# A change to a kernel

A Trainium2 kernel in raw Bass. Each change is traced through the code before it is run; then its result is given, and at the end why.

## The inputs

From the reference program:

~~~python
D_MODEL = 1024
BATCH = 1
SEQ = 256
DEPTH = 1
HEAD_DIM = 64
DSA_GROUPS = ((128, 1), (512, 4), (2048, 16))
DSA_HEADS_PER_GROUP = 4
DSA_HEADS = DSA_HEADS_PER_GROUP * len(DSA_GROUPS)
MOBA_HEADS = 8
MOBA_BLOCK = 256
MOBA_TOPK = 3
MOBA_Q_CHUNK = 64
D_FF = ((8 * D_MODEL // 3 + 127) // 128) * 128
DSA_WIDTH = DSA_HEADS * HEAD_DIM
MOBA_WIDTH = MOBA_HEADS * HEAD_DIM
DSA_OUT = DSA_HEADS_PER_GROUP * HEAD_DIM
IN_WIDTH = 3 * DSA_WIDTH + 3 * MOBA_WIDTH + 2 * D_MODEL
EPS = 1e-6
NEG = -1e30
f32 = jnp.float32
DEPTH_2 = 2
N_Q_A = 16
N_KV_A = 2
GROUP_A = N_Q_A // N_KV_A
WINDOW = 128
BLOCK = 128
N_H_B = 16
ROT_DIM = HEAD_DIM // 4
ROPE_THETA = 500000.0
D_FF_2 = -(-8 * D_MODEL // (3 * 256)) * 256
N_MIXERS = 2
N_A = (DEPTH_2 + 1) // 2
N_B = DEPTH_2 // 2
QKV_A = (N_Q_A + 2 * N_KV_A) * HEAD_DIM
QKV_B = 3 * N_H_B * HEAD_DIM
_drawn_inputs = setup_inputs
def setup_inputs(seed=0):
    out = dict(first_inputs(seed))
    for name, value in second_inputs(seed + 1).items():
        if name != "x":
            out[name + "_2"] = value
    return out
def setup_inputs(seed=0):
    import zlib
    import numpy as np
    out = dict(_drawn_inputs(seed))
    spreads = {}
    factors = {'norm_ffn1': 5.695,
     'norm_mix': 6.612,
     'norm_ffn2': 7.26,
     'norm_final': 2.768,
     'ada_b_2': 3.764,
     'norm1_g_2': 4.204,
     'q_norm_a_2': 8.0,
     'k_norm_a_2': 8.0,
     'sinks_a_2': 32.297,
     'norm2_g_2': 6.08}
    for name, (base, spread) in spreads.items():
        noise = np.random.default_rng([zlib.crc32(name.encode()), seed]).standard_normal(out[name].shape)
        drawn = base * np.exp(spread * noise) if base else spread * noise
        out[name] = __import__('jax').numpy.asarray(drawn.astype(out[name].dtype))
    for name, factor in factors.items():
        out[name] = (out[name] * factor).astype(out[name].dtype)
    return out
~~~

## The kernel

This version passes the check below. Parts that the changes do not touch are left out, as marked.

~~~python
from contextlib import ExitStack
import numpy as np
import concourse.bass as bass
from concourse import mybir
P = 128
S = 256
D = 1024
KD = D // P
FF = 2816
KF = FF // P
HD = 64
EPS = 1e-6
# ... lines 13 to 26 left out
TURNS = 3
# ... lines 28 to 62 left out
MIX3_OUTS = [(w, i) for i in range(KD) for w in ("k3", "v3", "q3")]
# ... lines 64 to 80 left out
LAST = {o: i for i, (o, k) in enumerate(TILES)}
# ... lines 82 to 105 left out
for _name, _n in (("g_ffn1", 8), ("g_mix", 8), ("g_ffn2", 8), ("g_fin", 8), ("n1", 16), ("n2", 16), ("adab", 96),
                  ("gq", 1), ("gqp", 1), ("gk", 1), ("gkp", 1), ("sink", 16)):
    VEC[_name] = (sum(n for _, n in VEC.values()), _n)
NVEC = sum(n for _, n in VEC.values())
CON = {}
for _name, _n in (("ident", P), ("ones", P), ("perm", P), ("tri", P), ("dmask", 3 * P), ("mask2", S), ("blk", 2),
                  ("invf", 1), ("dist", 4 * S)):
    CON[_name] = (sum(n for _, n in CON.values()), _n)
NCON = sum(n for _, n in CON.values())
def constants():
# ... lines 116 to 120 left out
    put("ident", i == j)
    put("ones", np.ones((P, P)))
# ... lines 123 to 128 left out
    put("tri", i > j)
# ... lines 130 to 177 left out
def two_blocks(nc: bass.Bass, x_in, stream, ada, con_in, c_in, pos_in, out):
    with ExitStack() as ctx:
        def sb(name, shape, dt=F32, scope=ctx):
            return scope.enter_context(nc.sbuf_tensor(name, shape, dt))
# ... lines 182 to 208 left out
        ps = ctx.enter_context(nc.psum_tensor("ps", [P, 8, 512], F32))
# ... lines 210 to 238 left out
        with ExitStack() as scope:
# ... lines 240 to 244 left out
            qt2 = sb("qt2", [P, TURNS, 4, S], F32, scope)
            s2 = sb("s2", [P, 4, 2, 2 + 3 * P], F32, scope)
            pT2 = sb("pT2", [P, 2, 2, 3 * P], F32, scope)
# ... lines 248 to 252 left out
            stk = sb("stk", [P, 32], F32, scope)
            nsink = sb("nsink", [P, 16], F32, scope)
            dgk = sb("dgk", [P, 2, S], F32, scope)
        with ExitStack() as scope:
            k3 = sb("k3", [P, 2, 2, S], F32, scope)
            q3 = sb("q3", [P, 2, 2, S], F32, scope)
            vt3 = sb("vt3", [P, 2, 2, S], F32, scope)
# ... lines 260 to 266 stand in the diff
        raw_in = [sem(f"raw_in{i}") for i in range(RAW)]
        first_in = [sem(f"first_in{i}") for i in range(2)]
        x_part = [sem(f"x_part{i}") for i in range(len(X_PARTS) - 1)]
        cond_in, pos_in_sem, ident_in, con_rest, stored = (sem(n) for n in ("cond_in", "pos_in", "ident_in", "con_rest", "stored"))
        hi_done, lo_done, gemm, ada_done = (sem(n) for n in ("hi_done", "lo_done", "gemm", "ada_done"))
        h_hi, h_lo, x_new, sq_done, ss_done = (sem(n) for n in ("h_hi", "h_lo", "x_new", "sq_done", "ss_done"))
        rs_sum, rs_var, rs_exp, rb_done, rf_exp, rf_done, rt_sum, rt_done, t_done = (
# ... lines 274 to 284 left out
        nsink_ok, sink2, s2_done, low2, exp2, norm2, t2_done, pT2_ok, pv2_done, o2_hi, o2_lo = (
            sem(n) for n in ("nsink_ok", "sink2", "s2_done", "low2", "exp2", "norm2", "t2_done", "pT2_ok", "pv2_done", "o2_hi", "o2_lo"))
        plain3, shifted3, vT3_done, v3_ok, z3_done, zm3, ln3, sp3, zr_hi, zr_lo, c3_done, d3, exp3, pv3_done, o3_hi, o3_lo, tri_ok = (
            sem(n) for n in ("plain3", "shifted3", "vT3_done", "v3_ok", "z3_done", "zm3", "ln3", "sp3", "zr_hi", "zr_lo", "c3_done", "d3", "exp3",
                             "pv3_done", "o3_hi", "o3_lo", "tri_ok"))
# ... lines 290 to 295 left out
        def k(name, i=0, n=None):
            n = CON[name][1] if n is None else n
            return con[:, CON[name][0] + i:CON[name][0] + i + n]
# ... lines 299 to 382 left out
        def _(e):
            at = [0]
            def tiles(upto, begin, operand):
                while at[0] < upto:
# ... lines 387 to 393 left out
                    if o[0] in PAIRED:
                        wh, wl = (ring(w, c, j * P, (j + 2) * P) for w in (whi, wlo))
                        for tt in range(2):
                            b, x_hi, x_lo = bank[:, tt * S:tt * S + S], r_hi[:, tt * P:tt * P + P], r_lo[:, tt * P:tt * P + P]
                            e.matmul(b, x_hi, wh, start=kt == 0 and tt == 0, stop=False, skip_group_check=True)
                            if j == 0 and tt == 0:
                                e.wait_ge(lo_done, c + 2)
                            e.matmul(b, x_hi, wl, start=False, stop=False, skip_group_check=True)
                            mm = e.matmul(b, x_lo, wh, start=False, stop=kt == KD - 1, skip_group_check=True)
                        at[0] = i + 2
                    else:
                        wh, wl = (ring(w, c, j * P, (j + 1) * P) for w in (whi, wlo))
                        shared = o[0] in ("wo2", "wo3") and o[1] % 2 == 1
                        e.matmul(bank, wh, r_hi, start=i == FIRST[o] and not shared, stop=False, skip_group_check=True)
                        e.matmul(bank, wh, r_lo, start=False, stop=False, skip_group_check=True)
                        if j == 0 or i == CH // 2 and c == 0:
                            e.wait_ge(lo_done, c + 2 if i else 1)
                        mm = e.matmul(bank, wl, r_hi, start=False, stop=i == LAST[o], skip_group_check=True)
                        at[0] = i + 1
                    if at[0] - 1 in MARKS:
                        mm.then_inc(gemm, 1)
# ... lines 415 to 425 left out
            def sums(s):
# ... lines 427 to 430 left out
                for i in range(n):
                    mm = e.matmul(bank[:, i * S:(i + 1) * S], k("ones"), ss[i][:], start=True, stop=True, skip_group_check=True)
                mm.then_inc(rs_sum, 1)
                e.wait_ge(rs_sum, s + 1)
            def root_columns():
                e.wait_ge(rb_done, 2)
                for tt in range(2):
                    mm = e.matmul(ps[:, 7, tt:tt + 1], Rb[:, tt * P:(tt + 1) * P], k("ident", 0, 1), start=True, stop=True, skip_group_check=True)
                mm.then_inc(rt_sum, 1)
# ... lines 440 to 485 left out
            def turn(dst, src, n):
                for j in range(n):
                    mm = e.transpose(dst[:, j * P:(j + 1) * P], src(j), k("ident"))
                return mm
            def times_values(pT, value, first, last):
                bank = ps[:, 7, :]
                for tt, cols in enumerate((slice(0, S), slice(P, S))):
                    for hh in range(2):
                        mm = e.matmul(bank[HD * hh:HD * hh + HD, cols], value(tt, hh), pT(hh)[:, S * tt:S + P * tt],
                                      start=first and tt == 0, stop=last and tt == 1, skip_group_check=True)
                return mm
            def mix1():
# ... lines 498 to 511 left out
                def upto(tick, tile=0):
                    tiles(c0 + tick * CH + tile, begin, operand)
                def scores(q, jp, hh):
                    half = slice(HD * hh, HD * hh + HD)
                    e.wait_ge(scaled1, SCALED1[("qa", 4 + jp)])
                    if q:
                        e.wait_ge(low1, 2 * q)
                    for tt in range(2):
                        for g in range(3):
                            i = 2 * g + jp
                            dst = ps[:, 3, g * P:(g + 1) * P] if tt == 0 else ps[:, 4 + g // 2, g % 2 * S:g % 2 * S + S]
                            mm = e.matmul(dst, q1[half, i, P * tt:P * tt + P], k1[half, i, 0:P + P * tt], start=True, stop=True,
                                          skip_group_check=True)
                    mm.then_inc(s1_done, 1)
                def pair_scores(p):
# ... lines 527 to 529 left out
                    for part in range(2):
                        for hh in range(2):
                            half = slice(HD * hh, HD * hh + HD)
                            mm = e.matmul(ps[:, 3 + hh, P * part:P + 2 * P * part], q1[half, i, P * part:P * part + P], k1[half, i, 0:P + P * part],
                                          start=True, stop=True, skip_group_check=True)
                    mm.then_inc(s1_done, 1)
                def keys_first(n, src):
                    if n:
                        e.wait_ge(pT1_ok, n)
                    turn(ps[:, 6, :], lambda j: src[:, j * P:(j + 1) * P], 3).then_inc(t1_done, 1)
                def outputs(no, i, turned, first, last):
                    e.wait_ge(pT1_ok, turned)
                    times_values(lambda hh: pT1[:, hh, :], lambda tt, hh: v1[:, tt, i * P + HD * hh:i * P + HD * hh + HD], first,
                                 last).then_inc(pv1_done, 1)
                def turns(jp, tick):
                    upto(tick)
# ... lines 546 to 549 left out
                    for g in range(3):
                        for hh in range(2):
                            u = 2 * g + hh
                            upto(tick + u // 4, u % 4 * 2)
                            if g and hh == 0:
                                outputs(3 * jp + g - 1, 2 * g - 2 + jp, 6 * jp + u, g == 1, False)
                            keys_first(6 * jp + u, sA[:, hh, g, :])
                    upto(tick + 1, 4)
                    outputs(3 * jp + 2, 4 + jp, 6 * jp + 6, False, True)
                upto(0, SUM_AT[1])
                sums(1)
                upto(5)
                root_columns()
                for q, (tick, jp, hh) in enumerate(SETS):
                    upto(tick)
                    scores(q, jp, hh)
                    if hh == 1:
                        turns(jp, tick + 3)
                for tick, p in PAIRS:
                    upto(tick)
                    pair_scores(p)
                    if p:
                        pair_turns(p - 1, upto, keys_first, outputs, tick, 3)
                pair_turns(3, upto, keys_first, outputs, 39, 6)
                upto(46)
            def pair_turns(p, upto, keys_first, outputs, tick, tile):
                upto(tick, tile)
# ... lines 577 to 579 left out
                for hh in range(2):
                    upto(tick, tile + 2 * hh)
                    keys_first(12 + 2 * p + hh, sA[:, hh, p % 2, :])
                upto(tick, tile + 4)
                outputs(6 + p, 6 + p, 12 + 2 * p + 2, True, True)
# ... lines 585 to 629 left out
            def mix2():
# ... lines 631 to 646 left out
                products = heads_product(3, o2hi, o2lo, o2_hi, o2_lo, free)
                def upto(tick, tile=0):
                    tiles(c0 + min(tick * CH + tile, 10 * CH), begin, operand)
                    if tick >= 10:
                        tiles(c0 + tick * CH + tile, *products)
                def turn_queries(n, w1, w2):
                    e.wait_ge(shifted2, 1 + 2 * n + 2 if n else 2)
                    if n == 2:
                        e.wait_ge(kT2_ok, 1)
                    elif n:
                        e.wait_ge(du2, n)
                    bank = ps[:, 2, :]
                    e.matmul(bank[:, 0:S], k("perm"), w1, start=True, stop=True, skip_group_check=True)
                    for tt in range(2):
                        mm = e.matmul(bank[:, S + 2 * tt:S + 2 * tt + 2], w2[:, tt * P:(tt + 1) * P], k("blk"), start=True, stop=True,
                                      skip_group_check=True)
                    mm.then_inc(x2_done, 1)
                def key_roots():
                    e.wait_ge(dgk_ok, 1)
                    e.wait_ge(du2, 2)
                    for hh in range(2):
                        mm = e.matmul(ps[HD * hh:HD * hh + HD, 2, 0:S], k("ones", 0, HD), dgk[:, hh, :], start=True, stop=True,
                                      skip_group_check=True)
                    mm.then_inc(kb2_done, 1)
                def scores(i):
                    e.wait_ge(f2, i + 2)
                    if i == 0:
                        e.wait_ge(kT2_ok, 1)
                        e.wait_ge(plain2, 5)
                    else:
                        e.wait_ge(low2, 4 * i)
                    for part in range(2):
                        for hh in range(2):
                            half = slice(HD * hh, HD * hh + HD)
# ... lines 681 to 695 stand in the diff
                        e.wait_ge(o2_lo, i)
                    else:
                        e.wait_ge(v2_ok, 1)
                    times_values(lambda hh: pT2[:, i % 2, hh, :], lambda tt, hh: v2[:, tt, HD * hh:HD * hh + HD], True, True).then_inc(pv2_done, 1)
                upto(0, SUM_AT[3])
                sums(3)
                upto(4)
                turn_queries(0, kt2[:, 1, :], kt2[:, 2, :])
                upto(4, 2)
                e.wait_ge(shifted2, 3)
# ... lines 706 to 728 stand in the diff
                operand = normed(5, S + 2)
                def begin(o, new):
                    n = MIX3_OUTS.index(o)
                    if new and n < 3:
                        e.wait_ge(x_new, 4 * KD + n + 1)
                    if new and n >= 5:
                        e.wait_ge(plain3, {5: 2, 6: 0, 7: 1}.get(n, n - 3) + 1)
                    return ps[:, mix3_bank(o), 0:S + 2]
                def free(m):
                    if m < 6:
                        e.wait_ge(plain3, 22 + m // 2)
                    else:
                        e.wait_ge(zm3, 16)
                products = heads_product(5, o3hi, o3lo, o3_hi, o3_lo, free)
                def upto(tick, tile=0):
                    tiles(c0 + min(tick * CH + tile, 24 * CH), begin, operand)
                    if tick >= 24:
# ... lines 746 to 754 stand in the diff
                    if i:
                        e.wait_ge(zm3, 2 * i)
                    for part in range(2):
                        for hh in range(2):
                            half = slice(HD * hh, HD * hh + HD)
                            mm = e.matmul(ps[:, 3 + hh, S * part:S + P * part], k3[half, b, 1, P * part:P * part + P], q3[half, b, 1, P * part:S],
                                          start=True, stop=True, skip_group_check=True)
                    mm.then_inc(z3_done, 1)
                def behind(i):
                    for hh in range(2):
                        n, c = 2 * (i % 2) + hh, ps[:, 5 + hh, :]
                        e.wait_ge(zr_lo, 2 * i + hh + 1)
                        if i == 0 and hh == 0:
                            e.wait_ge(tri_ok, 1)
                            e.wait_ge(plain3, 5)
# ... lines 770 to 797 stand in the diff
                mm = e.matmul(ps[:, 7, 0:S], Rb[:, 0:P], Rb[:], start=True, stop=True, skip_group_check=True)
            mm.then_inc(warmed, 1)
            ffn(0)
            down(0)
            mix1()
            up()
            wout()
# ... lines 805 to 813 left out
        def _(e):
            at = [1]
            def lo(upto):
                while at[0] < len(SEQ) and (SEQ[at[0]][0] == "a" or SEQ[at[0]][1] <= upto):
# ... lines 818 to 847 left out
            def rows_anew(s, part):
                e.wait_ge(rb_done, s + 1)
                a, b = part * KD // 2, (part + 1) * KD // 2
# ... lines 851 to 986 left out
            def rope_angles():
# ... lines 988 to 1003 left out
                for part in (c1, c2, c3):
                    then(e.scalar_tensor_tensor(b, c, -part, b, ALU.mult, ALU.add))
# ... lines 1006 to 1015 left out
            def mix1():
# ... lines 1017 to 1076 left out
                def heads_lo(n):
                    e.wait_ge(y1_hi, n + 1)
                    e.tensor_tensor(y1lo[:, n, :], ps[:, 7, 0:S], y1hi[:, n, :].bitcast(F32), ALU.subtract).then_inc(y1_lo, 1)
# ... lines 1080 to 1083 left out
                for t in range(46):
# ... lines 1085 to 1094 left out
                    for q, (tick, jp, hh) in enumerate(SETS):
# ... lines 1096 to 1099 left out
                        if hh and t == tick + 5:
                            heads_lo(jp)
                    for tick, p in PAIRS:
                        if t == tick + 3:
                            heads_lo(2 + p)
# ... lines 1105 to 1144 left out
            def mix2():
                c0 = C0["mix2"]
                e.tensor_scalar(nsink[:], v("sink", 0, 16), -1.0, None, ALU.mult).then_inc(nsink_ok, 1)
                def plain(o, dst, bias):
# ... lines 1149 to 1153 left out
                    e.tensor_tensor(dst, bank[:, 0:S], Rb[:], ALU.mult).then_inc(plain2, 1)
# ... lines 1155 to 1164 left out
                def key_roots():
                    e.wait_ge(r2_ok, 1)
                    for hh in range(2):
                        for tt in range(2):
                            g = e.tensor_scalar(dgk[:, hh, tt * P:(tt + 1) * P], k("ident"), stk[:, 2 * tt + hh:2 * tt + hh + 1], None, ALU.mult)
                    g.then_inc(dgk_ok, 1)
# ... lines 1171 to 1174 left out
                def softened(i):
# ... lines 1176 to 1179 left out
                    for hh in range(2):
                        for tt in range(2):
                            s = s2[:, b, hh, (1 if tt == 0 else 2 + P):(1 + P if tt == 0 else 2 + 3 * P)]
# ... lines 1183 to 1185 left out
                def normed(i):
# ... lines 1187 to 1190 left out
                    for hh in range(2):
                        e.wait_ge(v_step.sem, v_step.n - 1 + hh)
                        for tt in range(2):
                            s = s2[:, b, hh, (1 if tt == 0 else 2 + P):(1 + P if tt == 0 else 2 + 3 * P)]
                            t = e.tensor_scalar(s, s, mx2[:, b, hh, 4 + tt:5 + tt], None, ALU.mult)
                    t.then_inc(norm2, 1)
                def heads_lo(i):
                    e.wait_ge(o2_hi, i + 1)
                    e.tensor_tensor(o2lo[:, i, :], ps[:, 7, 0:S], o2hi[:, i, :].bitcast(F32), ALU.subtract).then_inc(o2_lo, 1)
                for t in range(1, 18):
# ... lines 1201 to 1215 left out
                    if t == 4:
                        roots(0, stk, None)
                        key_roots()
                    if 0 <= t - 7 < KD:
                        normed(t - 7)
                    if t - 10 in WO2_AT:
                        residuals(3, WO2_AT[t - 10], c0 + t + 3)
# ... lines 1223 to 1233 stand in the diff
                    if t == 12:
                        modulate(1)
                    if t == 14:
                        shift_lo(1)
                for ms in ((2, 3), (4, 5), (6, 7)):
                    residuals(3, ms, c0 + 20)
                lo(c0 + 21)
            def mix3():
                c0 = C0["mix3"]
                def plain(o):
# ... lines 1244 to 1249 left out
                    if i > 1:
                        if w[0] == "v":
                            e.wait_ge(vT3_done, i - 1)
# ... lines 1253 to 1256 left out
                    e.tensor_tensor((k3, q3, vt3)[j][:, b, 0, :], bank[:, 0:S], Rb[:], ALU.mult).then_inc(plain3, 1)
                def masked(i):
# ... lines 1259 to 1261 left out
                    for hh in range(2):
                        e.tensor_tensor(z3[:, 2 * (i % 2) + hh, 0, :], ps[:, 3 + hh, 0:3 * P], k("dmask"), ALU.add).then_inc(zm3, 1)
                def softplus(i):
                    for hh in range(2):
                        z = z3[:, 2 * (i % 2) + hh]
                        e.wait_ge(ln3, 2 * i + hh + 1)
                        e.scalar_tensor_tensor(z[:, 2, :], z[:, 0, :], 0.0, z[:, 1, :], ALU.max, ALU.add).then_inc(sp3, 1)
                    for hh in range(2):
                        z = z3[:, 2 * (i % 2) + hh]
                        v_step.mark(e.scalar_tensor_tensor(z[:, 3, :], z[:, 0, :], 0.0, z[:, 1, :], ALU.min, ALU.subtract))
                def low_part(i):
                    for hh in range(2):
                        n = 2 * (i % 2) + hh
                        e.wait_ge(zr_hi, 2 * i + hh + 1)
                        e.tensor_tensor(zr3[:, n, 1, :], z3[:, n, 2, :], zr3[:, n, 0, :].bitcast(F32), ALU.subtract).then_inc(zr_lo, 1)
                def logs(i):
                    for hh in range(2):
                        z = z3[:, 2 * (i % 2) + hh]
                        e.wait_ge(c3_done, 2 * i + hh + 1)
                        e.tensor_tensor(z[:, 1, :], z[:, 3, :], ps[:, 5 + hh, 0:3 * P], ALU.subtract).then_inc(d3, 1)
                def heads_lo(i):
                    e.wait_ge(o3_hi, i + 1)
                    e.tensor_tensor(o3lo[:, i, :], ps[:, 7, 0:S], o3hi[:, i, :].bitcast(F32), ALU.subtract).then_inc(o3_lo, 1)
                for t in range(1, 32):
                    i, phase = divmod(t - 1, 3)
# ... lines 1287 to 1289 left out
                    if t == 3:
                        for w in ("k3", "v3", "q3"):
                            plain((w, 0))
                    elif t > 3 and i < KD:
                        plain((("k3", "v3", "q3")[phase], i))
                    if t - 24 in WO2_AT:
                        residuals(5, WO2_AT[t - 24], c0 + t + 3)
                    if phase == 1 and 0 < i <= KD:
# ... lines 1298 to 1311 stand in the diff
                        shift_lo(3)
                for ms in ((2, 3), (4, 5), (6, 7)):
                    residuals(5, ms, c0 + 34)
                lo(c0 + 35)
            e.memset(Rb[:], 0.0).then_inc(zeroed, 1)
            v_step.mark(e.memset(shift[:], 0.0))
            e.wait_ge(x_part[0], 16)
# ... lines 1319 to 1338 left out
        def _(e):
            at = [1]
            def hi(upto):
                while at[0] < len(SEQ) and (SEQ[at[0]][0] == "a" or SEQ[at[0]][1] <= upto):
# ... lines 1343 to 1345 left out
                    if kind == "w":
# ... lines 1347 to 1349 left out
                        e.activation(ring(whi, n), raw[:, s % RAW, :], ACT.Copy).then_inc(hi_done, 1)
            def first_hi(i):
# ... lines 1352 to 1354 left out
                e.activation(ring(whi, 0)[:, a], raw[:, 0, a], ACT.Copy).then_inc(hi_done, 1)
            def exp_ln_table():
                e.add_instruction(mybir.InstLoadActFuncSet(name=nc.get_next_instruction_name(), act_func_set_id=EXP_LN_SET))
            def operand_hi(s, m):
# ... lines 1359 to 1362 left out
                e.activation(hhi[:, m, 0:S], x[:, m, :], ACT.Copy, scale=gain(s, m)).then_inc(h_hi, 1)
            def rows_hi(s, c, per, part):
                for m in range(part * KD // 2, (part + 1) * KD // 2):
# ... lines 1366 to 1368 left out
            def squares(s, m):
                for i in range(SQUARES[s]):
                    if m >= 3:
                        e.wait_ge(ss_done, sum_no(s, m - 2, i))
                    dst = ss[i][:] if m == 0 else sq[i][:, m % 2, :]
                    e.activation(dst, x[:, m, :], ACT.Square, scale=v("g_fin", m) if i else 1.0).then_inc(sq_done, 1)
# ... lines 1375 to 1391 left out
            def shift_hi(j):
# ... lines 1393 to 1395 left out
                e.activation(hhi[:, :, S:S + 2], shift[:, layer, half, :, :], ACT.Copy).then_inc(sh_hi, 1)
# ... lines 1397 to 1405 left out
            def hidden_hi(n, f):
                e.wait_ge(hid_f, n * KF + f + 1)
                e.activation(hidhi[:, f, :], hidf[:, f % 3, :], ACT.Copy).then_inc(hid_hi, 1)
# ... lines 1409 to 1452 left out
            def mix1():
                c0 = C0["mix1"]
                def values(i, o):
                    e.wait_ge(gemm, END[o])
                    if i == 0:
                        e.wait_ge(rt_done, 1)
                    bank = ps[:, mix1_bank(o), :]
                    for tt in range(2):
                        t = e.activation(v1[:, tt, i * P:(i + 2) * P], bank[:, tt * S:tt * S + S], ACT.Copy, scale=rtok[:, tt:tt + 1])
                    t.then_inc(valued1, 1)
                def exps(q, hh):
                    s, mx = sA[:, hh], st1[:, hh, :]
                    for tt in range(2):
                        e.wait_ge(low1, 2 * q + tt + 1)
                        e.activation(s[:, :, tokens(tt)], s[:, :, tokens(tt)], ACT.Exp, bias=mx[:, 4 + tt:5 + tt], scale=-1.0,
                                     accum_out=mx[:, 6 + tt:7 + tt]).then_inc(exp1, 1)
# ... lines 1469 to 1474 left out
                def turned(n):
                    e.wait_ge(t1_done, n + 1)
                    if n > 1:
                        e.wait_ge(pv1_done, n // 2)
                    e.activation(pT1[:, n % 2, :], ps[:, 6, 0:3 * P], ACT.Copy).then_inc(pT1_ok, 1)
                def heads_hi(n, product):
                    e.wait_ge(pv1_done, product)
                    e.activation(y1hi[:, n, :], ps[:, 7, 0:S], ACT.Copy).then_inc(y1_hi, 1)
                for t in range(46):
                    if t == 2:
                        estimate(1)
                    if t in (8, 10, 12):
                        values(t - 8, ("va", t - 8))
                    if t == 21:
                        values(6, ("vb", 0))
                    if t == 27:
                        values(8, ("vb", 2))
                    for q, (tick, jp, hh) in enumerate(SETS):
                        if hh and t == tick + 3:
                            for n in range(4):
                                turned(6 * jp + n)
                        if hh and t == tick + 4:
                            for n in range(4, 6):
                                turned(6 * jp + n)
                            heads_hi(jp, 3 * jp + 3)
                    hi(c0 + t + 4)
                    for q, (tick, jp, hh) in enumerate(SETS):
                        if t == tick:
                            exps(q, hh)
                    for tick, p in PAIRS:
                        if t == tick + 2:
                            turned(12 + 2 * p)
                            turned(12 + 2 * p + 1)
                    for tick, p in PAIRS:
                        if t == tick:
                            pair_exps(p)
                        if t == tick + 2:
                            heads_hi(2 + p, 6 + p + 1)
# ... lines 1513 to 1517 left out
            def up():
                c0 = C0["up"]
                def merged_hi(m):
                    e.wait_ge(mg_sum, m + 1)
                    e.activation(mghi[:, m, :], mg[:, m % 2, 0, :], ACT.Copy).then_inc(mg_hi, 1)
# ... lines 1523 to 1543 left out
            def mix2():
# ... lines 1545 to 1553 left out
                    e.wait_ge(a_step.sem, a_step.n)
                    e.activation(st[:, 8:12], st[:, 4:8], ACT.Exp, scale=-0.5).then_inc(exp2r, 1)
                def exps(i):
                    b = i % 4
                    for hh in range(2):
                        for tt in range(2):
                            e.wait_ge(low2, 4 * i + 2 * hh + tt + 1)
# ... lines 1561 to 1571 stand in the diff
                for t in range(1, 18):
                    if t == 2:
                        estimate(3)
                    if t == 12:
                        closing_estimate()
                    if t == 3:
                        shifted(1, kt2[:, 1, :], kt2[:, 2, :], kt2[:, 0, :], stk[:, 30:31])
                        shifted(2, vt2[:, 1, :], None, vt2[:, 0, :], stk[:, 31:32])
                    if 0 <= t - 3 < KD:
                        i = t - 3
                        if i >= TURNS:
                            e.wait_ge(f2, i - TURNS + 2)
                        shifted(i + 3, qt2[:, i % TURNS, 0, :], qt2[:, i % TURNS, 1, :], q2[:, i, :], st2[:, i, 30:31])
                    if t == 4:
                        estimate_roots(0, stk)
                        e.wait_ge(vT2_done, 1)
                        e.activation(v2[:], ps[:, 6, 0:S].rearrange("p (t f) -> p t f", t=2), ACT.Copy).then_inc(v2_ok, 1)
# ... lines 1589 to 1602 stand in the diff
                        operands(4, WO2_AT[t - 10])
                for ms in ((2, 3), (4, 5), (6, 7)):
                    operands(4, ms)
# ... lines 1606 to 1612 stand in the diff
                    e.wait_ge(plain3, MIX3_OUTS.index((w, i)) + 1)
                    e.activation(buf[:, b, 1, :], buf[:, b, 0, :], ACT.Identity, bias=st3[:, b, j:j + 1],
                                 scale=HD ** -0.5 if w[0] == "q" else 1.0).then_inc(shifted3, 1)
                def log_terms(i):
                    for hh in range(2):
                        z = z3[:, 2 * (i % 2) + hh]
                        e.wait_ge(zm3, 2 * i + hh + 1)
# ... lines 1620 to 1624 left out
                def high_part(i):
                    for hh in range(2):
                        n = 2 * (i % 2) + hh
                        e.wait_ge(sp3, 2 * i + hh + 1)
                        e.activation(zr3[:, n, 0, :], z3[:, n, 2, :], ACT.Copy).then_inc(zr_hi, 1)
                def exps(i):
                    for hh in range(2):
# ... lines 1632 to 1637 stand in the diff
                for t in range(1, 32):
                    i, phase = divmod(t - 1, 3)
                    if t == 2:
                        estimate(5)
                    if t == 3:
                        for w in ("k3", "v3", "q3"):
                            shifted(w, 0)
                    elif t > 3 and i < KD:
                        shifted(("k3", "v3", "q3")[phase], i)
                    if phase == 1:
# ... lines 1648 to 1663 stand in the diff
                        operands(6, WO2_AT[t - 24])
                for ms in ((2, 3), (4, 5), (6, 7)):
                    operands(6, ms)
                hi(c0 + 36)
            exp_ln_table()
            operand_hi(0, 0)
            first_hi(0)
# ... lines 1671 to 1697 left out
        def _(e):
# ... lines 1699 to 1723 left out
                    e.wait_ge(rope_ok, 1)
                e.tensor_tensor(w3, w1, rope[:, cos, :], ALU.mult).then_inc(cos2, 1)
            def rotated(n, w0, w3, w4):
                e.wait_ge(cos2, n + 1)
                e.wait_ge(du2, n + 1)
                e.tensor_tensor(w0, w3, w4, ALU.add).then_inc(f2, 1)
# ... lines 1730 to 1736 stand in the diff
                z.then_inc(sink2, 1)
            sums(0, range(1, KD))
            sums(1, range(1, KD))
            biases()
            sums(2, range(1, KD))
            sums(3, range(1, KD))
            for i in range(4):
# ... lines 1744 to 1746 left out
            for i in range(KD):
                w = qt2[:, i % TURNS]
# ... lines 1749 to 1757 left out
def layout(inputs):
# ... lines 1759 to 1771 left out
    w["q3"], w["k3"], w["v3"] = (a["wqkv_b_2"][0][:, i * D:(i + 1) * D] for i in range(3))
# ... lines 1773 to 1808 left out
~~~

## The check

Each version is built for the chip and then run in the instruction-level simulator with its race detector on. The run must end, and the outputs must be finite and agree with the reference within bounds. A version can fail by a data race, a semaphore race, a deadlock, NaN or inf, wrong values, a read of memory that it has not written, or a refusal by the build. The simulator fills memory that was never written with NaN and refuses most reads of bytes that still belong to an earlier tile.

## Change 1, to the kernel above

~~~diff
--- before.py
+++ after.py
@@ -260,7 +260,7 @@
             v3 = sb("v3", [P, 2, 2, P], F32, scope)
             z3 = sb("z3", [P, 4, 4, 3 * P], F32, scope)
             zr3 = sb("zr3", [P, 4, 2, 3 * P], F32R, scope)
-            trir = sb("trir", [P, P], F32R, scope)
+            trir = sb("trir", [P, 2, P], F32R, scope)
             o3hi = sb("o3hi", [P, KD, S], F32R, scope)
             o3lo = sb("o3lo", [P, KD, S], F32R, scope)
             st3 = sb("st3", [P, 2, 4], F32, scope)
@@ -681,15 +681,19 @@
                             mm = e.matmul(ps[:, 3 + hh, P * part:P + 2 * P * part], q2[half, i, P * part:P * part + P], kT2[half, 0:P + P * part],
                                           start=True, stop=True, skip_group_check=True)
                     mm.then_inc(s2_done, 1)
-                def keys_first(i, hh):
+                def keys_first(i):
                     e.wait_ge(norm2, i + 1)
-                    n = 2 * i + hh
-                    if n:
-                        e.wait_ge(pT2_ok, n)
+                    if i:
+                        e.wait_ge(pT2_ok, 2 * i)
                     else:
                         e.wait_ge(plain2, 6)
-                    s = s2[:, i % 4, hh, :]
-                    turn(ps[:, 6, :], lambda j: s[:, (1, 2 + P, 2 + 2 * P)[j]:(1, 2 + P, 2 + 2 * P)[j] + P], 3).then_inc(t2_done, 1)
+                    if i > 1:
+                        e.wait_ge(o2_lo, i - 1)
+                    for j in range(6):
+                        dst = ps[:, 6, j * P:(j + 1) * P] if j < 4 else ps[:, 7, (j - 2) * P:(j - 1) * P]
+                        o = (1, 2 + P, 2 + 2 * P)[j % 3]
+                        mm = e.transpose(dst, s2[:, i % 4, j // 3, o:o + P], k("ident"))
+                    mm.then_inc(t2_done, 1)
                 def outputs(i):
                     e.wait_ge(pT2_ok, 2 * i + 2)
                     if i:
@@ -706,23 +710,21 @@
                 turn(ps[:, 6, :], lambda j: vt2[:, 1, j * P:(j + 1) * P], 2).then_inc(vT2_done, 1)
                 upto(4, 6)
                 turn_queries(1, qt2[:, 0, 0, :], qt2[:, 0, 1, :])
-                for t in range(5, 16):
-                    if 0 <= t - 6 < KD:
-                        upto(t)
+                upto(5, 2)
+                key_roots()
+                upto(5, 4)
+                turn_queries(2, qt2[:, 1, 0, :], qt2[:, 1, 1, :])
+                for t in range(6, 16):
+                    upto(t, 1)
+                    if t - 6 < KD:
                         scores(t - 6)
-                    if t == 5:
-                        upto(t, 2)
-                        key_roots()
-                    if 0 <= t - 8 < KD:
-                        upto(t, 3)
+                    if t > 7:
                         outputs(t - 8)
-                    if 0 < t - 4 < KD:
-                        upto(t, 4)
+                    upto(t, 4)
+                    if t - 4 < KD:
                         turn_queries(t - 3, qt2[:, (t - 4) % TURNS, 0, :], qt2[:, (t - 4) % TURNS, 1, :])
-                    for hh in range(2):
-                        if 0 <= t - 7 < KD:
-                            upto(t, 5 + 2 * hh)
-                            keys_first(t - 7, hh)
+                    if 0 <= t - 7 < KD:
+                        keys_first(t - 7)
                 upto(18)
             def mix3():
                 c0 = C0["mix3"] * CH
@@ -746,9 +748,12 @@
                         tiles(c0 + tick * CH + tile, *products)
                 def turn_values(i):
                     e.wait_ge(shifted3, 3 * i + 2)
-                    if i > 1:
-                        e.wait_ge(o3_lo, i - 1)
-                    turn(ps[:, 7, :], lambda j: vt3[:, i % 2, 1, j * P:(j + 1) * P], 2).then_inc(vT3_done, 1)
+                    if i:
+                        e.wait_ge(zm3, 2 * i)
+                        e.wait_ge(v3_ok, i)
+                    for j in range(2):
+                        mm = e.transpose(ps[:, 3 + j, 3 * P:4 * P], vt3[:, i % 2, 1, j * P:(j + 1) * P], k("ident"))
+                    mm.then_inc(vT3_done, 1)
                 def scores(i):
                     b = i % 2
                     e.wait_ge(shifted3, 3 * i + 3)
@@ -770,28 +775,32 @@
                         if i:
                             e.wait_ge(d3, 2 * i - 1 + hh)
                         for part in range(2):
-                            e.matmul(c[:, 0:3 * P], trir[:], zr3[:, n, part, :], start=part == 0, stop=False, skip_group_check=True)
-                        e.matmul(c[:, P:S], k("ones"), z3[:, n, 2, S:3 * P], start=False, stop=True, skip_group_check=True).then_inc(c3_done, 1)
+                            e.matmul(c[:, 0:3 * P], trir[:, 0, :], zr3[:, n, part, :], start=part == 0, stop=False, skip_group_check=True)
+                        for part in range(2):
+                            mm = e.matmul(c[:, P:S], trir[:, 1, :], zr3[:, n, part, S:3 * P], start=False, stop=part == 1, skip_group_check=True)
+                        mm.then_inc(c3_done, 1)
                 def outputs(i):
                     e.wait_ge(exp3, 2 * i + 2)
-                    e.wait_ge(v3_ok, min(i + 2, KD))
+                    e.wait_ge(v3_ok, i + 1)
+                    if i:
+                        e.wait_ge(o3_lo, i)
                     times_values(lambda hh: z3[:, 2 * (i % 2) + hh, 1, :], lambda tt, hh: v3[:, i % 2, tt, HD * hh:HD * hh + HD], True,
                                  True).then_inc(pv3_done, 1)
                 upto(0, SUM_AT[5])
                 sums(5)
-                for i in range(KD + 2):
-                    if 0 < i <= KD:
-                        upto(3 * i + 1)
-                        scores(i - 1)
+                for i in range(1, KD + 1):
+                    upto(3 * i + 1)
+                    if i > 2:
+                        outputs(i - 3)
                     if i > 1:
-                        upto(3 * i + 2, 2)
-                        outputs(i - 2)
-                    if 0 < i <= KD:
-                        upto(3 * i + 3, 6)
-                        behind(i - 1)
-                    if i < KD:
-                        upto(3 * i + 3, 7)
-                        turn_values(i)
+                        behind(i - 2)
+                    turn_values(i - 1)
+                    scores(i - 1)
+                upto(27, 6)
+                outputs(KD - 2)
+                behind(KD - 1)
+                upto(29, 2)
+                outputs(KD - 1)
                 upto(32)
             e.wait_ge(zeroed, 1)
             for _ in range(WARM):
@@ -1223,11 +1232,11 @@
                     lo(c0 + t + 3)
                     if 0 <= t - 6 < KD:
                         softened(t - 6)
+                    if 0 <= t - 8 < KD:
+                        heads_lo(t - 8)
                     if 0 <= t - 4 < KD:
                         i = t - 4
                         partner(i + 1, qt2[:, i % TURNS, 3, :], 1, st2[:, i, :])
-                    if 0 <= t - 8 < KD:
-                        heads_lo(t - 8)
                     if 0 <= t - 4 < KD:
                         i = t - 4
                         roots(i + 1, st2[:, i, :], -(HD ** -0.5))
@@ -1298,14 +1307,18 @@
                         softplus(i - 1)
                     lo(c0 + t + 3)
                     if phase == 0 and 0 < i <= KD:
+                        if i > 2:
+                            heads_lo(i - 3)
+                        if i > 1:
+                            logs(i - 2)
                         masked(i - 1)
-                    if phase == 1:
-                        if 0 < i <= KD:
-                            low_part(i - 1)
-                        if i > 1:
-                            heads_lo(i - 2)
-                    if phase == 2 and 0 < i <= KD:
-                        logs(i - 1)
+                    if phase == 1 and 0 < i <= KD:
+                        low_part(i - 1)
+                    if t == 27:
+                        heads_lo(KD - 2)
+                        logs(KD - 1)
+                    if t == 29:
+                        heads_lo(KD - 1)
                     if t == 25:
                         modulate(3)
                     if t == 27:
@@ -1561,11 +1574,13 @@
                             s = s2[:, b, hh, (0 if tt == 0 else 1 + P):(1 + P if tt == 0 else 2 + 3 * P)]
                             e.activation(s, s, ACT.Exp, bias=mx2[:, b, hh, tt:tt + 1], scale=-1.0,
                                          accum_out=mx2[:, b, hh, 2 + tt:3 + tt]).then_inc(exp2, 1)
-                def turned(i, hh):
-                    e.wait_ge(t2_done, 2 * i + hh + 1)
+                def turned(i):
+                    e.wait_ge(t2_done, i + 1)
                     if i > 1:
                         e.wait_ge(pv2_done, i - 1)
-                    e.activation(pT2[:, i % 2, hh, :], ps[:, 6, 0:3 * P], ACT.Copy).then_inc(pT2_ok, 1)
+                    both = pT2[:, i % 2].rearrange("p h c -> p (h c)")
+                    e.activation(both[:, 0:4 * P], ps[:, 6, :], ACT.Copy).then_inc(pT2_ok, 1)
+                    e.activation(both[:, 4 * P:6 * P], ps[:, 7, S:2 * S], ACT.Copy).then_inc(pT2_ok, 1)
                 def heads_hi(i):
                     e.wait_ge(pv2_done, i + 1)
                     e.activation(o2hi[:, i, :], ps[:, 7, 0:S], ACT.Copy).then_inc(o2_hi, 1)
@@ -1589,14 +1604,12 @@
                     if 0 <= t - 8 < KD:
                         heads_hi(t - 8)
                     hi(c0 + t + 4)
-                    if 0 <= t - 7 < KD:
-                        turned(t - 7, 0)
                     if 0 <= t - 6 < KD:
                         exps(t - 6)
+                    if 0 <= t - 7 < KD:
+                        turned(t - 7)
                     if 0 <= t - 4 < KD:
                         estimate_roots(t - 4 + 1, st2[:, t - 4, :])
-                    if 0 <= t - 7 < KD:
-                        turned(t - 7, 1)
                     if t == 13:
                         shift_hi(1)
                     if t - 10 in WO2_AT:
@@ -1606,7 +1619,8 @@
                 hi(c0 + 22)
             def mix3():
                 c0 = C0["mix3"]
-                e.activation(trir[:], k("tri"), ACT.Copy).then_inc(tri_ok, 1)
+                e.activation(trir[:, 0, :], k("tri"), ACT.Copy)
+                e.activation(trir[:, 1, :], k("ones"), ACT.Copy).then_inc(tri_ok, 1)
                 def shifted(w, i):
                     j, b = "kqv".index(w[0]), i % 2
                     buf = (k3, q3, vt3)[j]
@@ -1632,6 +1646,10 @@
                         z = z3[:, 2 * (i % 2) + hh, 1, :]
                         e.wait_ge(d3, 2 * i + hh + 1)
                         e.activation(z, z, ACT.Exp).then_inc(exp3, 1)
+                def values(i):
+                    e.wait_ge(zm3, 2 * i + 2)
+                    e.wait_ge(vT3_done, i + 1)
+                    e.activation(v3[:, i % 2, :, :], ps[:, 3:5, 3 * P:4 * P], ACT.Copy).then_inc(v3_ok, 1)
                 def heads_hi(i):
                     e.wait_ge(pv3_done, i + 1)
                     e.activation(o3hi[:, i, :], ps[:, 7, 0:S], ACT.Copy).then_inc(o3_hi, 1)
@@ -1648,16 +1666,18 @@
                         if 0 < i <= KD:
                             high_part(i - 1)
                     hi(c0 + t + 4)
-                    if phase == 1 and i > 1:
-                        heads_hi(i - 2)
                     if phase == 0 and 0 < i <= KD:
+                        if i > 2:
+                            heads_hi(i - 3)
+                        if i > 1:
+                            exps(i - 2)
+                        values(i - 1)
                         log_terms(i - 1)
-                    if phase == 2:
-                        if 0 < i <= KD:
-                            exps(i - 1)
-                        if i < KD:
-                            e.wait_ge(vT3_done, i + 1)
-                            e.activation(v3[:, i % 2, :, :], ps[:, 7, 0:S].rearrange("p (t f) -> p t f", t=2), ACT.Copy).then_inc(v3_ok, 1)
+                    if t == 27:
+                        heads_hi(KD - 2)
+                        exps(KD - 1)
+                    if t == 29:
+                        heads_hi(KD - 1)
                     if t == 26:
                         shift_hi(3)
                     if t - 24 in WO2_AT:
@@ -1730,7 +1750,7 @@
             def sinks(i):
                 e.wait_ge(nsink_ok, 1)
                 if i >= 4:
-                    e.wait_ge(t2_done, 2 * (i - 4) + 2)
+                    e.wait_ge(t2_done, i - 3)
                 for hh in range(2):
                     for c in (0, P + 1):
                         z = e.tensor_copy(s2[:, i % 4, hh, c:c + 1], nsink[:, i + KD * hh:i + KD * hh + 1])
~~~

### Trace

1. Hunks in order.
- `trir` becomes `[P, 2, P]`.
- mix2 PE: `keys_first(i)` does six transposes, four into bank 6 and two into bank 7 columns 256:512, with one `t2_done` increment. The mix2 loop is reordered.
- mix3 PE: `turn_values` moves from bank 7 to banks 3 and 4, columns 384:512. `behind` uses `trir[:, 1, :]` on both zr parts. `outputs` waits on `v3_ok` i+1 and `o3_lo` i. The loop is reordered, with a tail at 27,6 and 29,2.
- DVE: mix2 `heads_lo` moves ahead of `partner`. mix3 `heads_lo`, `logs` and `low_part` move.
- ACT: `turned(i)` makes two copies. `trir` gets two writes. `values` is new. `heads_hi` and `exps` move.
- `sinks` waits on `t2_done` i-3.

2. `trir` and `behind`. Does PE see both halves? ACT writes the tri half without an increment, then the ones half with `tri_ok`. ScalarE is a strict FIFO, and `e.wait_ge(tri_ok, 1)` stands before the first `behind`. The old term was ones times `z3[:, n, 2, S:3 * P]`. The new one is ones times zr parts 0 and 1 over the same 128 columns, which sum to that value. `start=False` keeps the group open and part 1 stops it. Shapes are 128 by 128 into `c[:, P:S]`. The values are sound.

3. Counts for `t2_done`. It now rises once per i. `turned(i)` waits on i+1. `sinks(4)` waits on 1, which is `keys_first(0)` complete, and `sinks(7)` waits on 4. Slot i%4 is therefore free. `pT2_ok` rises twice per i: `keys_first(1)` waits on 2 and `outputs(0)` waits on 2. These counts agree.

4. `turned(i)` layout. Bank 6 takes transposes j=0..3 and bank 7 columns 256:512 takes j=4,5, since (j-2)*128 is 256 and 384. The flattened pT2 row has 768 columns: 512 from bank 6, then `ps[:, 7, S:2 * S]` into 512:768. Head 1 begins at 384, which is j=3. The layout holds. Slot i%2 of pT2 is guarded by `pv2_done` i-1.

5. Bank 7 in mix2. It now carries the product of `outputs` in columns 0:256 and transposes in 256:512. The Trainium skill's PSUM page says any two engines on one bank and quadrant collide even at disjoint columns, reads included, so order has to hold by bank.
PE trip t=8: `scores(2)`, `outputs(0)`, `turn_queries(5, ...)`, `keys_first(1)`. `outputs(0)` writes bank 7 and raises `pv2_done` to 1. ACT then runs `e.wait_ge(pv2_done, i + 1)` and reads `ps[:, 7, 0:S]` in `heads_hi(0)`. DVE reads the same columns in `heads_lo(0)` after `o2_hi` 1.
`keys_first(1)` waits on `norm2` 2 and `pT2_ok` 2; `if i > 1` skips `o2_lo`. Does either wait imply that `heads_hi(0)` has finished?

6. Waits of `keys_first(1)`, one at a time.
- `pT2_ok` 2 comes from `turned(0)` in ACT tick 7, before `heads_hi(0)` in tick 8.
- `norm2` 2 comes from `normed(1)` in DVE tick 8. It is printed before `lo`, `softened(2)` and `heads_lo(0)`, so it does not cover `heads_lo(0)`. `normed(1)` needs exps of i=1, which ACT runs in tick 7, again before `heads_hi(0)`.
- `turn_queries(5)` before it waits on `shifted2` 13 and `du2` 5. ACT's `shifted` for t-3=5 is in tick 8, and DVE's `partner` for that turn can be no later than tick 8. The printed part of ACT's tick 8 puts `shifted` ahead of `heads_hi(0)`, since the block with `shifted(i + 3, ...)` precedes `heads_hi(t - 8)`. `du2` 5 belongs to the query n=4 chain, already turned in an earlier trip.

Nothing here orders PE's transposes j=4,5 into bank 7 after the two reads.

7. Middle trip, t=11. PE issues `outputs(3)`, then `turn_queries(8, ...)` as t-4=7, then `keys_first(4)`. That waits on `o2_lo` 3, which is `heads_lo(2)`. The product just written is number 3, and its readers are `heads_hi(3)` and `heads_lo(3)`; the latter raises `o2_lo` to 4. The wait is one short for this loop order. `norm2` 5 comes from `normed(4)` in DVE tick 11, ahead of `heads_lo(3)`.
Last trip with `keys_first`, t=14: `outputs(6)`, then `keys_first(7)` waits on `o2_lo` 6, while `heads_lo(6)` raises 7. From t=12 there are no queries between the two, so they are closer still. Could a product tile in `upto(t, 4)` wait on head i-1? The tile order is left out. The early trips with no products (t=8 and 9) are open regardless.

8. The other direction: `outputs(i)` waits on `pT2_ok` 2i+2 and `o2_lo` i, so it comes after both copies and all earlier reads. That direction is closed, and columns 0:256 are never overwritten early. The fault is the bank shared at one time, not lost bytes.

9. mix2 deadlock. For t=8, `keys_first(1)` needs exps(1), `normed(1)` and `turned(0)`. `turned(0)` needs only `t2_done` 1 from t=7. ACT now runs exps(t-6) before `turned(t-7)`; exps needs `low2`, from `softened(t-6)` after `scores(t-6)`, which PE issues first in trip t. No cycle shows.

10. mix3 steady state, i=3. PE: `outputs(0)`, `behind(1)`, `turn_values(2)`, `scores(2)`. DVE: `heads_lo(0)`, `logs(1)`, `masked(2)`. ACT: `heads_hi(0)`, `exps(1)`, `values(2)`, `log_terms(2)`. `turn_values(2)` waits on `zm3` 4 and `v3_ok` 2, so banks 3 and 4 have no reader. `values(2)` waits on `zm3` 6, after `masked(2)`. v3 slot 0 is freed by `heads_hi(0)` waiting on `pv3_done` 1, which also frees z part 1. These orders hold.

11. mix3 tail. `free(m)` for m of 6 or more waits only on `zm3` 16, while `values(7)` now reads banks 3 and 4 after that same count. If that product uses one of those banks before `outputs(7)` waits on `v3_ok` 8, a second bank overlap exists. The bank map and tile order are left out, so this stays possible only.

12. Weighing. The missing order in mix2 between `keys_first(i)` writing bank 7 and `heads_hi(i-1)`/`heads_lo(i-1)` reading it is present from i=1 and is met before mix3. No value fault or cycle was found ahead of it. The forecast is that the race detector reports a PSUM conflict on bank 7.

Verdict before the run: it fails with a data race (chance of passing: 17 in 100).

### Result

The version failed with a data race.

~~~text
PsumBankConflict: PSUM bank conflict (core 0): PE WRITE(ps) and the earlier Activation READ(ps) both use PSUM bank 7, partitions 0-31, and nothing orders them: the earlier instruction is Activation instruction #486 and engine PE is only synchronized with Activation instructions through #483.
Prior Instruction I-15867 : ACT Activation wait:S[pv2_done]>=1 out=[dt.float32r@o2hi_set:[[2048, 128], [1, 256]]] in=[dt.float32@ps_set+3584:[[4096, 128], [1, 256]], 0, 1, 0] func=ActivationFunctionType.Copy  update:S[o2_hi]++1
Current Instruction I-6803 :  PE Matmult out=[dt.float32@ps_set+3840:[[4096, 128], [1, 128]]] in=[dt.float32@con_set:[[2179, 128], [1, 128]], dt.float32@s2_set+1288:[[3088, 128], [1, 128]]] start_tensor_calc=True stop_tensor_calc=True is_transpose=True tile_size=(128, 128) tile_position=(0, 0) 
~~~

## Trying a fix

Steps 5 to 7 found this fault. ACT instruction #486 is `heads_hi(0)`, waiting `pv2_done` 1, while PE knows ACT only through #483; I-6803 is the first bank 7 transpose of `keys_first(1)`. The repair supplies `o2_lo` i from i=1. Step 11's likely overlap, `free` against `values(7)`, gets `v3_ok`.

~~~diff
--- before.py
+++ after.py
@@ -688,6 +688,6 @@
                     else:
                         e.wait_ge(plain2, 6)
-                    if i > 1:
-                        e.wait_ge(o2_lo, i - 1)
+                    if i:
+                        e.wait_ge(o2_lo, i)
                     for j in range(6):
                         dst = ps[:, 6, j * P:(j + 1) * P] if j < 4 else ps[:, 7, (j - 2) * P:(j - 1) * P]
@@ -742,4 +742,5 @@
                     else:
                         e.wait_ge(zm3, 16)
+                        e.wait_ge(v3_ok, KD)
                 products = heads_product(5, o3hi, o3lo, o3_hi, o3_lo, free)
                 def upto(tick, tile=0):
~~~

`o2_lo` i comes from `heads_lo(i-1)`, itself behind `heads_hi(i-1)`, so both bank 7 readers finish before the transposes. Both need only `outputs(i-1)`, already issued, and tick t work; the old `keys_first` already waited at tile 7 for ACT work behind the same `hi`, so a cycle is unlikely. `v3_ok` 8 needs `turn_values(7)`, issued before the scores that `zm3` 16 needs. The left-out product order in mix3 remains the main risk. Chance of passing: 77 in 100.

The patched version passed the check.

The pass confirms that the order it needed on bank 7 is there; the patched version was not run on a chip. The patch cures the fault. It gives up some overlap: the four bank 6 transposes of `keys_first(i)` now also wait for `o2_lo` i, though only j=4 and j=5 need it. The `v3_ok` line guesses at the left-out bank map, and no run tested it alone.

## Why change 1 failed

Between two engines, order in PSUM goes by bank and quadrant, not by column: the Trainium skill's PSUM page states it, and the check enforces it. In the original kernel the transposes of `keys_first` stayed in bank 6, and the products in bank 7 were guarded by `o2_lo` i in `outputs`. The page measured overlapping TensorE writes and ScalarE reads at disjoint columns raising errors, with colliding reads mostly wrong, so on a chip this overlap could raise the error and give wrong values (not run).

The trace in hindsight. The forecast was right; steps 5 and 6 decided it, and step 7 correctly found the wait one short for later trips.

Step 6 errs in a detail: for `turn_queries(5)` it offers "ACT's `shifted` for t-3=5 is in tick 8". By the counts in the printed waits, `shifted2` 13 is met by i=4, in ACT tick 7: 3 + 2·5 = 13. Since this is even earlier than `heads_hi(0)`, the finding stands. Step 1 also lists `low_part` among the calls that move in mix3, but the diff only rewrites its condition: before and after, `low_part(i - 1)` runs at `phase == 1` with `0 < i <= KD`. Nothing later in the trace rests on that.

The result confirms step 7's claim that the early trips are open, for t=8. It does not settle the product-tile question there, which rests on left-out lines. Step 11's second overlap, `free` lacking a wait for `values(7)`, rests on the left-out bank map too. The patched version closes it with `e.wait_ge(v3_ok, KD)`; whether the check would have reported it was not run.

To carry over. When transposes move into spare columns of a PSUM bank that also holds a product, check that the first new write is ordered, directly or through other waits, after every read of the product just issued in the same quadrants, including the first trips that an `if i > 1` leaves unguarded.
